# A change to a kernel

A Trainium2 kernel in Tile. Each change is traced through the code before it is run; then its result is given, and at the end why.

## The inputs

From the reference program:

~~~python
D_MODEL = 1024
BATCH = 1
SEQ = 1024
DEPTH = 1
ML_HEADS = 4
ML_DIM = 64
ML_WIDTH = ML_HEADS * ML_DIM
ML_CHUNK = 64
CONV_W = 4
DA_HEADS = 4
DA_QK_DIM = 32
DA_V_DIM = 2 * DA_QK_DIM
DA_WIDTH = DA_HEADS * DA_V_DIM
NSA_HEADS = 8
NSA_GROUPS = 2
NSA_REP = NSA_HEADS // NSA_GROUPS
NSA_DIM = 64
NSA_WIDTH = NSA_HEADS * NSA_DIM
NSA_KV = NSA_GROUPS * NSA_DIM
CMP_BLOCK = 32
CMP_STRIDE = 16
CMP_HIDDEN = 4 * NSA_DIM
SEL_BLOCK = 64
SEL_TOPK = 16
WINDOW = 512
Q_BLOCK = 128
D_MIX = ML_WIDTH + DA_WIDTH + NSA_WIDTH
D_FF = 4 * D_MODEL
EPS = 1e-6
FORCE_SCORE = 1e4
IN_SIZES = (ML_WIDTH, ML_WIDTH, ML_WIDTH, ML_WIDTH, ML_HEADS, ML_HEADS,
            2 * DA_HEADS * DA_QK_DIM, 2 * DA_HEADS * DA_QK_DIM, DA_WIDTH,
            NSA_WIDTH, NSA_KV, NSA_KV, NSA_KV, NSA_KV, NSA_KV, NSA_KV, 3 * NSA_HEADS)
IN_COLS = sum(IN_SIZES)
kernel_name = 'hybrid_mlstm_diffattn_nsa_block'
F32 = jnp.float32
_drawn_inputs = setup_inputs
def setup_inputs(seed: int = 0) -> dict:
    key = jax.random.key(seed)
    ks = jax.random.split(key, 18)
    def nrm(k, shape, scale):
        return jax.random.normal(k, shape, F32) * scale
    x = nrm(ks[0], (BATCH, SEQ, D_MODEL), 1.0)
    norm1 = 1.0 + nrm(ks[1], (DEPTH, D_MODEL), 0.02)
    w_in = nrm(ks[2], (DEPTH, D_MODEL, IN_COLS), D_MODEL ** -0.5)
    ml_conv = nrm(ks[3], (DEPTH, CONV_W, 2 * ML_WIDTH), CONV_W ** -0.5)
    ig_bias = nrm(ks[4], (DEPTH, ML_HEADS), 0.1)
    fg_bias = jnp.linspace(3.0, 6.0, ML_HEADS, dtype=F32)[None, :] + nrm(ks[5], (DEPTH, ML_HEADS), 0.01)
    ml_gate_bias = jnp.concatenate([ig_bias, fg_bias], axis=-1)
    ml_norm = 1.0 + nrm(ks[6], (DEPTH, ML_WIDTH), 0.02)
    da_lambda = nrm(ks[7], (DEPTH, 4, DA_QK_DIM), 0.1)
    da_norm = 1.0 + nrm(ks[8], (DEPTH, DA_WIDTH), 0.02)
    nsa_pe = nrm(ks[9], (DEPTH, 2, CMP_BLOCK, NSA_DIM), 0.1)
    nsa_w1 = nrm(ks[10], (DEPTH, 2, CMP_BLOCK * NSA_DIM, CMP_HIDDEN), (CMP_BLOCK * NSA_DIM) ** -0.5)
    nsa_w2 = nrm(ks[11], (DEPTH, 2, CMP_HIDDEN, NSA_DIM), CMP_HIDDEN ** -0.5)
    w_out = nrm(ks[12], (DEPTH, D_MIX, D_MODEL), D_MIX ** -0.5)
    norm2 = 1.0 + nrm(ks[13], (DEPTH, D_MODEL), 0.02)
    w_ff1 = nrm(ks[14], (DEPTH, D_MODEL, D_FF), D_MODEL ** -0.5)
    w_ff2 = nrm(ks[15], (DEPTH, D_FF, D_MODEL), D_FF ** -0.5)
    final_norm = 1.0 + nrm(ks[16], (D_MODEL,), 0.02)
    return {'x': x, 'norm1': norm1, 'w_in': w_in, 'ml_conv': ml_conv, 'ml_gate_bias': ml_gate_bias,
            'ml_norm': ml_norm, 'da_lambda': da_lambda, 'da_norm': da_norm, 'nsa_pe': nsa_pe,
            'nsa_w1': nsa_w1, 'nsa_w2': nsa_w2, 'w_out': w_out, 'norm2': norm2,
            'w_ff1': w_ff1, 'w_ff2': w_ff2, 'final_norm': final_norm}
def setup_inputs(seed=0):
    import zlib
    import numpy as np
    out = dict(_drawn_inputs(seed))
    spreads = {}
    factors = {'ml_norm': 83.631,
     'da_norm': 110.864,
     'nsa_pe': 38.638,
     'norm2': 12.252,
     'final_norm': 23.56,
     'nsa_w1': 3.465,
     'nsa_w2': 2.956}
    for name, (base, spread) in spreads.items():
        noise = np.random.default_rng([zlib.crc32(name.encode()), seed]).standard_normal(out[name].shape)
        drawn = base * np.exp(spread * noise) if base else spread * noise
        out[name] = jnp.asarray(drawn.astype(out[name].dtype))
    for name, factor in factors.items():
        out[name] = (out[name] * factor).astype(out[name].dtype)
    return out
~~~

## The kernel

This version passes the check below. Parts that the changes do not touch are left out, as marked.

~~~python
import math
from contextlib import ExitStack
import concourse.bass as bass
import concourse.tile as tile
from concourse import mybir
from concourse._compat import with_exitstack
F32 = mybir.dt.float32
F32R = mybir.dt.float32r
BF16 = mybir.dt.bfloat16
AF = mybir.ActivationFunctionType
ALU = mybir.AluOpType
AX = mybir.AxisListType
PSUM = bass.MemoryType.PSUM
P = 128
S = 1024
D = 1024
NT = S // P
KT = D // P
# ... lines 19 to 22 left out
C_MLQ, C_MLK, C_MLV, C_MLO, C_MLI = 0, 256, 512, 768, 1024
C_DAQ, C_DAK, C_DAV = 1032, 1288, 1544
C_NSQ, C_KC, C_VC, C_KS, C_VS, C_KW, C_VW, C_NSG = 1800, 2312, 2440, 2568, 2696, 2824, 2952, 3080
def f32(ap):
    return ap.bitcast(F32)
# ... lines 28 to 49 left out
):
# ... lines 51 to 54 left out
    w_out_r = w_out[0].rearrange("(kt p) c -> p kt c", p=P)
    w1_r = w_ff1[0].rearrange("(kt p) c -> p kt c", p=P)
    w2_r = w_ff2[0].rearrange("(kt p) c -> p kt c", p=P)
    def rows_bc(src, n, off=0):
        return bass.AP(tensor=src.tensor, offset=src.offset + off, ap=[[0, P], [1, n]])
# ... lines 60 to 78 stand in the diff
        total = [sum(c for c, _ in st) / w for st, w in streams]
        while True:
            live = [i for i, (st, _) in enumerate(streams) if pos[i] < len(st)]
            if not live:
                return
            i = min(live, key=lambda z: done[z] / max(total[z], 1e-9))
            c, fn = streams[i][0][pos[i]]
            pos[i] += 1
            done[i] += c
            fn()
    def merged(*streams):
        res = []
        def rec(c, fn):
# ... lines 92 to 99 stand in the diff
        nc.scalar.activation(hi, src, AF.Copy, scale=scale)
        if scale == 1.0:
            nc.vector.tensor_tensor(lo, src, f32(hi), op=ALU.subtract)
        else:
            nc.vector.scalar_tensor_tensor(lo, src, scale, f32(hi), op0=ALU.mult, op1=ALU.subtract)
    ident = const.tile([P, P], F32, name="ident")
# ... lines 106 to 108 left out
    identb = const.tile([P, P], BF16, name="identb")
# ... lines 110 to 118 left out
    def norm_pre(name, xt, g_bc, t):
        junk = unit(f"{name}_j{t}")
        ss = small("n_ss", 1)
        nc.scalar.activation(junk, xt, AF.Square, accum_out=ss)
        r = rstd_of("n", ss, 1, D)
        nc.vector.scalar_tensor_tensor(junk, xt, r[:, 0:1], g_bc, op0=ALU.mult, op1=ALU.mult)
# ... lines 125 to 137 stand in the diff
    hTl = T_tiles("hTl")
    g1 = unit("g1")
    xts = []
# ... lines 141 to 146 left out
    def T_mov(tiles, kt, h):
        return tiles[h][kt // 2][:, kt % 2, :]
    def T_stat(tiles, kt, t):
        tt = t % 4
# ... lines 151 to 158 left out
    mlv = mlstk.enter_context(tc.tile_pool(name="mlv", bufs=1, side="right"))
    vaug = mlv.tile([P, NT, 4, 65], F32, name="vaug", bufs=1)
# ... lines 161 to 163 left out
    with tc.tile_pool(name="wA", bufs=1, side="right") as wA:
# ... lines 165 to 169 left out
        def w_split(name, raw, n, g0=None):
            wh = wA.tile([P, KT, NA], F32R, tag="hi", name=f"{name}_hi", bufs=2)
            wl = wA.tile([P, KT, NA], F32R, tag="lo", name=f"{name}_lo", bufs=2)
            for q in range(2):
                k = slice(4 * q, 4 * q + 4)
                hi_lo(raw[:, k, 0:n], wh[:, k, 0:n], wl[:, k, 0:n])
            if g0 is not None:
                hi_lo(wg[:, :, g0:g0 + 8], wh[:, :, n:n + 8], wl[:, :, n:n + 8])
            return wh, wl
        def w_tok(name, w, t, evac):
            wh, wl = w
            pt = bank_any(f"{name}_p{t}")
            i = 0
            for kt in range(KT):
                for a, b in ((hTh, wh), (hTl, wh), (hTh, wl)):
                    nc.tensor.matmul(pt[:, :NA], T_stat(a, kt, t), b[:, kt, :], start=(i == 0), stop=(i == 23))
                    i += 1
            evac(t, pt)
# ... lines 188 to 204 left out
        xs = [norm_pre("n1", xts[0], g1, 0)]
# ... lines 206 to 214 left out
        for nm, c0, g0, ev in (("pB", C_MLV, 0, evB), ("pC", C_DAV, 8, evC)):
# ... lines 216 to 220 left out
        w = w_split("pD", raw, 256, 16)
        for t in range(NT):
            w_tok("pD", w, t, evD)
# ... lines 224 to 230 stand in the diff
            nc.sync.dma_start(raw, w_in_r[:, :, c0:c0 + P])
            wh = wT.tile([P, KT, P], F32R, tag="hi", name=f"{name}_hi", bufs=2)
            wl = wT.tile([P, KT, P], F32R, tag="lo", name=f"{name}_lo", bufs=2)
            hi_lo(raw, wh, wl)
# ... lines 235 to 241 stand in the diff
                    nc.tensor.matmul(pt, a[:, kt, :], T_mov(b, kt, h), start=(i == 0), stop=(i == 23))
                    i += 1
            evac(h, pt)
        return [(0.1, load), (5.2, lambda: half(0)), (5.2, lambda: half(1))]
    def run(tasks):
        for _, fn in tasks:
            fn()
    def ahead(groups):
        res = []
        for i, g in enumerate(groups):
            if i == 0:
                res.append(g[0])
            if i + 1 < len(groups):
                res.append(groups[i + 1][0])
            res.extend(g[1:])
        return res
# ... lines 258 to 262 left out
    def ml_conv_silu(j):
        zp = unit(f"zp{j}")
        def ev(h, pt):
            nc.scalar.copy(zp[:, 512 * h:512 * h + 512], pt)
            if h == 0:
                return
            cv = unit(f"mlqk{j}")
            nc.vector.tensor_scalar(cv, zp, cw[:, j, 3:4], None, op0=ALU.mult)
            for d in range(1, 4):
                nc.vector.scalar_tensor_tensor(cv[:, d:S], zp[:, 0:S - d], cw[:, j, 3 - d:4 - d], cv[:, d:S],
# ... lines 273 to 279 stand in the diff
        dbg("mlq0", mlq[0]); dbg("mlk1", mlk[1]); dbg("gif", gif.rearrange("p a b -> p (a b)")); dbg("gns", gns.rearrange("p a b -> p (a b)"))
        dbg("dav1", dav[1].rearrange("p a b -> p (a b)"))
    gmix = const.tile([P, 512], F32, name="gmix")
# ... lines 283 to 299 left out
    NR = NT * 4
    identr = mlp.tile([NR, NR], F32R, name="identr", bufs=1)
# ... lines 302 to 313 left out
    nc.vector.tensor_scalar(l_a, fpre, -1.0, None, op0=ALU.mult)
    nc.vector.tensor_tensor(l_a, l_a, fpre, op=ALU.min)
    nc.scalar.activation(l_a, l_a, AF.Exp)
# ... lines 317 to 330 stand in the diff
    nc.vector.tensor_copy(uT, pr[0:NR, P:2 * P])
    cmx = mrow("cmx")
    zrow = mrow("zrow")
    nc.vector.memset(zrow, 0.0)
    nc.vector.tensor_tensor_scan(cmx, zrow, uT, -3.0e38, ALU.add, ALU.max)
# ... lines 336 to 342 stand in the diff
    nc.vector.tensor_copy(g1r, p1[0:1, 0:2 * NR])
    mp = mrow("mp", NR, 1)
    nc.vector.memset(mp, 0.0)
    mrd = mrow("mrd", NR, 1, F32R)
# ... lines 347 to 353 left out
    cm = mrow("cm", dt=F32R)
    nc.vector.tensor_scalar(cm, cmx, mcol[:, 0:1], None, op0=ALU.max)
    cmf = f32(cm)
    nc.vector.tensor_scalar(mcol[:, 1:2], cmf[:, P - 1:P], -1.0, None, op0=ALU.mult)
    er = mrow("er")
    nc.scalar.activation(er, cmf, AF.Exp, bias=mcol[:, 0:1], scale=-1.0)
# ... lines 360 to 366 stand in the diff
    nc.vector.tensor_copy(cols.rearrange("p a c h -> p (a c h)"), pcol[:, 0:3 * NR])
    nc.vector.tensor_scalar(cols[:, 1], cols[:, 1], 0.125, None, op0=ALU.mult)
    nc.vector.tensor_scalar(msk, msk, er[:, P - 1:P], None, op0=ALU.mult)
    nc.tensor.matmul(pcol[:, 128:128 + 2 * NT], par.rearrange("p a m -> p (a m)"), msk, start=True, stop=True)
    slast = mlp.tile([P, NT, 2], F32, name="slast", bufs=1)
    nc.vector.tensor_copy(slast.rearrange("p c j -> p (c j)"), pcol[:, 128:128 + 2 * NT])
    cst = [None]
# ... lines 374 to 397 stand in the diff
            nc.vector.tensor_tensor(kw_, pk[:, 0:256].rearrange("p (h d) -> p h d", h=4),
                                    cols[:, 1, c, :, None].to_broadcast([P, 4, 64]), op=ALU.mult)
        ml_st[c] = Wt, kw_
# ... lines 401 to 436 stand in the diff
        den = small("mlden", 4)
        nc.vector.scalar_tensor_tensor(den, num[:, :, 64], -1.0, num[:, :, 64], op0=ALU.mult, op1=ALU.max)
        nc.vector.tensor_tensor(den, den, cols[:, 2, c, :], op=ALU.max)
# ... lines 440 to 446 left out
        nc.sync.dma_start(yml_d[c * P:(c + 1) * P, :], yv)
    ml_tasks = [(2.0, lambda: ml_a(0))]
    for c in range(NT):
# ... lines 450 to 474 stand in the diff
                raws[nm] = [unit(f"{nm}T{g}") for g in range(2)]
            for g in range(2):
                dst = raws[nm][g]
                r = slice(64 * g, 64 * g + 64)
                eng = nc.scalar.copy if g == 0 else nc.vector.tensor_copy
                eng(dst[0:64, 512 * h:512 * h + 512], pt[r, :])
                if h == 0:
                    eng(dst[64:128, 0:511], pt[r, 1:512])
                else:
                    eng(dst[64:128, 511:1023], pt[r, :])
        return proj_T(nm, c0, ev)
# ... lines 486 to 499 left out
    def compress(v, nm):
        st = {}
        w1v = nsa_w1[0, v].rearrange("(a p) f -> p a f", p=P)
        def part(a4):
# ... lines 504 to 513 left out
            for aa in range(4):
                a = 4 * a4 + aa
                blk = small("blk", 2 * NCB)
                for g in range(2):
                    src = raws[nm][g].rearrange("p (c s) -> p c s", s=16)
# ... lines 519 to 522 left out
        def fin():
# ... lines 524 to 539 left out
            po = bank(f"cmpo{nm}", tag="ot")
# ... lines 541 to 552 left out
            else:
                for g in range(2):
                    for m in range(2):
                        nc.tensor.matmul(po[0:NCB, g * 64:(g + 1) * 64],
                                         hid[:, m * 2 * NCB + g * NCB:m * 2 * NCB + (g + 1) * NCB],
                                         w2c[:, 1, m, :], start=(m == 0), stop=(m == 1))
                for r in range(2):
                    nc.vector.tensor_scalar(vcs[64 * r:64 * r + NCB, r].rearrange("p g d -> p (g d)"),
# ... lines 561 to 571 stand in the diff
    mlstk.close()
    mdiag = const.tile([P, P], BF16, name="mdiag")
    nc.gpsimd.memset(mdiag, 0.0)
    nc.gpsimd.affine_select(out=mdiag, in_=mdiag, compare_op=ALU.is_ge, fill=NEG, base=0,
# ... lines 576 to 587 left out
    wk = wstk.enter_context(tc.tile_pool(name="wk", bufs=2, side="right"))
    yda = [unit(f"yda{i}", (P, 4, 256)) for i in range(2)]
    nlam = const.tile([P, 1], F32, name="nlam")
    def da_lam():
# ... lines 592 to 596 left out
        nc.vector.tensor_tensor(lp, l4[:, 0:4:2, :], l4[:, 1:4:2, :], op=ALU.mult)
        lam_s = small("lam_s", 2, bufs=1)
        nc.vector.tensor_reduce(lam_s, lp, axis=AX.X, op=ALU.add)
        nc.scalar.activation(lam_s, lam_s, AF.Exp)
        nc.vector.tensor_tensor(nlam, lam_s[:, 1:2], lam_s[:, 0:1], op=ALU.subtract)
# ... lines 602 to 628 stand in the diff
        qs = slice(qt * P, (qt + 1) * P)
# ... lines 630 to 650 stand in the diff
        nc.vector.reciprocal(cf, dens[:, 1:2])
        nc.vector.scalar_tensor_tensor(cf, cf, dens[:, 0:1], nlam, op0=ALU.mult, op1=ALU.mult)
        nc.vector.scalar_tensor_tensor(ps_[0][:, :kl], ps_[1][:, :kl], cf[:, 0:1], ps_[0][:, :kl],
                                       op0=ALU.mult, op1=ALU.add)
        st["att"].append(ps_[0])
# ... lines 656 to 662 stand in the diff
            for k in range(n):
                nc.tensor.transpose(pt[:, k * P:(k + 1) * P], st["att"][hh][:, (k0 + k) * P:(k0 + k + 1) * P], ident)
            a_ = wk.tile([P, 512], F32, tag="dPT", name=f"daPT{j}_{qt}_{k0}_{hh}", bufs=3)
            nc.scalar.copy(a_[:, :n * P], pt[:, :n * P])
            aT.append(a_)
        for k in range(n):
            kt = k0 + k
            for hh in range(2):
                h = 2 * j + hh
                nc.tensor.matmul(st["po"][64 * hh:64 * hh + 64, 0:P], dav[kt // 4][:, kt % 4, h * 64:(h + 1) * 64],
                                 aT[hh][:, k * P:(k + 1) * P], start=(kt == 0), stop=(kt == qt))
    def da_fin(j, qt, st):
        po = st["po"]
# ... lines 676 to 686 left out
    for j in range(2):
        for qt in range(NT):
            st = {}
            sc_t = [(0.12 * (qt + 1) + 0.2, lambda j=j, qt=qt, hh=hh, st=st: da_score(j, qt, hh, st)) for hh in range(2)]
            if j == 1 and qt == 0:
                sc_t.insert(0, (0.1, lambda: da_stack(1)))
            da_tasks += sc_t if prev is None else merged((sc_t, 1.0), (prev, 1.0))
# ... lines 694 to 734 stand in the diff
    def ns_cmp(qt):
        st = ns_st[qt]
        gt = gns[:, qt, :].rearrange("p (h b) -> p h b", b=3)
        sps = bank(f"nsc{qt}")
# ... lines 739 to 741 left out
            nc.tensor.matmul(o, st["QS"][:, h, :], kcs_h[:, g, :], start=True, stop=False)
            nc.tensor.matmul(o, st["QS"][:, h, :], kcs_l[:, g, :], start=False, stop=False)
# ... lines 744 to 749 left out
        for h in range(8):
            nc.scalar.activation(pc[:, h, :], sps[:, h * 64:(h + 1) * 64], AF.Exp, bias=nmc[:, h:h + 1],
                                 accum_out=dn[:, h:h + 1])
# ... lines 753 to 756 left out
        pt = bank(f"nscT{qt}")
# ... lines 758 to 761 left out
        py = bank(f"nscy{qt}")
# ... lines 763 to 769 left out
    def ns_max(qt):
        st = ns_st[qt]
        tasks = []
        for bi, br in enumerate(("s", "w")):
            k0, nk = ns_range(br, qt)
            kl = nk * P
            for pi, off in enumerate(range(0, kl, 512)):
                w = min(512, kl - off)
# ... lines 778 to 784 stand in the diff
                        if br == "w" and qt >= 4 and off == 0:
                            seq.append((identb, mtail, o, o + P))
                        if off + w == kl:
                            seq.append((identb, mdiag, o + w - P, o + w))
                        for z, (a, b, c0, c1) in enumerate(seq):
                            nc.tensor.matmul(mx_[:, c0:c1], a, b, start=(z == 0), stop=(z == len(seq) - 1))
                    n = len(hs)
                    dst = (st["nm"] if pi == 0 else st["nm2"])[:, 8 * bi + h0:8 * bi + h0 + n]
# ... lines 793 to 799 left out
        def rows():
            pt = bank(f"nsr{qt}")
            nc.tensor.transpose(pt[0:16, 0:P], st["nm"], ident)
# ... lines 803 to 808 left out
    def ns_attn(qt):
        st = ns_st[qt]
        units = [(bi, br, k) for bi, br in enumerate(("s", "w")) for k in range(ns_range(br, qt)[1])]
        tasks = []
# ... lines 813 to 825 stand in the diff
                                        pattern=[[0, 8], [1, P]], channel_multiplier=-1)
            if br == "w" and qt >= 4 and k == 0:
                nc.gpsimd.affine_select(out=pv, in_=pv, compare_op=ALU.is_gt, fill=0.0, base=0,
                                        pattern=[[0, 8], [-1, P]], channel_multiplier=1)
            st["p", br, k] = pT
        def pv_(bi, br, k):
            k0, nk = ns_range(br, qt)
            kt = k0 + k
# ... lines 834 to 840 stand in the diff
            if nk == 1:
# ... lines 842 to 851 stand in the diff
                st["oT", br] = oT
        for i, u in enumerate(units):
            tasks.append((0.9, lambda u=u: score(*u)))
            if i > 0:
                tasks.append((0.9, lambda u=units[i - 1]: pv_(*u)))
        tasks.append((0.9, lambda u=units[-1]: pv_(*u)))
        return tasks
    def ns_fin(qt):
        st = ns_st[qt]
        gt = gns[:, qt, :].rearrange("p (g r b) -> p g r b", g=2, b=3)
        pd = bank(f"nsd{qt}")
        for i, (br, g) in enumerate((b, g) for b in ("s", "w") for g in range(2)):
            nc.tensor.matmul(pd[32 * i:32 * i + 32, :], ones32, st["acc", br][:, g, :], start=True, stop=True)
        dsb = wk.tile([P, 4, P], F32, tag="tmp", name=f"dsb{qt}", bufs=2)
        nc.scalar.copy(dsb.rearrange("p r q -> p (r q)"), pd)
        pt = bank(f"nsdT{qt}", (P, 4, P))
        for r in range(4):
            nc.tensor.transpose(pt[:, r, :], dsb[:, r, :], ident)
        cf = st["cf"][:, 0:16].rearrange("p (b g r) -> p b g r", b=2, g=2)
        nc.vector.reciprocal(cf, pt.rearrange("p r (b g z) -> p b g r z", b=2, g=2)[:, :, :, :, 0])
        for bi in range(2):
            nc.vector.tensor_tensor(cf[:, bi], cf[:, bi], gt[:, :, :, 1 + bi], op=ALU.mult)
        y = ynsu[qt // 2][:, qt % 2, :]
        for bi, br in enumerate(("s", "w")):
            pt = bank(f"nsy{br}{qt}", (P, 4, P))
            for r in range(4):
                nc.tensor.transpose(pt[:, r, :], st["oT", br][:, r, :], ident)
            tmp = wk.tile([P, 2, 4, 64], F32, tag="tmp", name=f"ytmp{br}{qt}", bufs=2)
            nc.vector.tensor_tensor(tmp, pt.rearrange("p r (g d) -> p g r d", g=2),
                                    cf[:, bi, :, :, None].to_broadcast([P, 2, 4, 64]), op=ALU.mult)
# ... lines 882 to 893 stand in the diff
    mTh, mTl = [], []
    yml = [unit(f"ymlb{i}", (P, 4, 256)) for i in range(2)]
    for i in range(2):
        nc.sync.dma_start(yml[i], yml_d[i * 512:(i + 1) * 512, :].rearrange("(t p) c -> p t c", p=P))
    for qt in range(NT):
# ... lines 899 to 905 stand in the diff
                else:
                    src = ynsu[qt // 2][:, qt % 2, k * P:(k + 1) * P]
                nc.tensor.transpose(pt[:, k, :], src, ident)
            hi_lo(pt, hi[:, 4 * q:4 * q + 4, :], lo[:, 4 * q:4 * q + 4, :])
# ... lines 910 to 915 left out
    with tc.tile_pool(name="wo", bufs=1, side="right") as wop:
        woh, wol = [], []
        for kt in range(KT):
# ... lines 919 to 927 left out
        for t in range(NT):
            nc.sync.dma_start(x2[t], x[t * P:(t + 1) * P, :])
        for t in range(NT):
            for n in range(2):
                ns_ = slice(512 * n, 512 * n + 512)
                pt = bank_any(f"wo{n}{t}")
                i = 0
                for kt in range(KT):
                    for a, b in ((mTh, woh), (mTl, woh), (mTh, wol)):
                        nc.tensor.matmul(pt, a[t][:, kt, :], b[kt][:, ns_], start=(i == 0), stop=(i == 23))
                        i += 1
                nc.vector.tensor_tensor(x2[t][:, ns_], x2[t][:, ns_], pt, op=ALU.add)
# ... lines 940 to 945 left out
            xs = norm_pre("n2", x2[t], g2, t)
# ... lines 947 to 950 left out
    def ff_load(c):
        fs = slice(c * FC, (c + 1) * FC)
        r1 = [ffp.tile([P, 4, FC], F32, tag="raw", name=f"f1r{c}_{i}", bufs=4) for i in range(2)]
        res = []
# ... lines 955 to 961 left out
    def ff_load2(c):
        res = []
        for i in range(2):
# ... lines 965 to 969 left out
            res.append((a, b))
        return res
    def ff1(c, w):
        res = []
# ... lines 974 to 991 stand in the diff
            res.append((ah, al))
        return res
    def ff2(c, act, w):
        for t in range(NT):
            ts_ = slice(t * P, (t + 1) * P)
            for n in range(2):
                ns_ = slice(512 * n, 512 * n + 512)
                pt = bank_any(f"ff2_{c}_{t}_{n}")
                i = 0
                for k in range(2):
                    for a, b in ((0, 0), (1, 0), (0, 1)):
                        nc.tensor.matmul(pt, act[k][a][:, ts_], w[k][b][:, ns_], start=(i == 0), stop=(i == 5))
                        i += 1
                nc.vector.tensor_tensor(x2[t][:, ns_], x2[t][:, ns_], pt, op=ALU.add)
# ... lines 1006 to 1029 left out
def kernel(**inputs):
# ... lines 1031 to 1037 left out
    for name in _INS:
        a = _np.ascontiguousarray(inputs[name])
        arrays[f"in_{name}_dram"] = a
        args.append(nc.dram_tensor(f"in_{name}_dram", a.shape, _mybir.dt.from_np(a.dtype), kind="ExternalInput").ap())
    for i, (shape, dtype) in enumerate(_OUTS):
        dt = _mybir.dt.from_np(_np.dtype(dtype))
        args.append(nc.dram_tensor(f"out_{i}_dram", shape, dt, kind="ExternalOutput").ap())
# ... lines 1045 to 1048 left out
~~~

## The check

Each version is built for the chip and then run in the instruction-level simulator with its race detector on. The run must end, and the outputs must be finite and agree with the reference within bounds. A version can fail by a data race, a semaphore race, a deadlock, NaN or inf, wrong values, a read of memory that it has not written, or a refusal by the build. The simulator fills memory that was never written with NaN and refuses most reads of bytes that still belong to an earlier tile. Tile gives a tile its slot at its first write; tiles of one tag take their slots in the order in which the code first writes them, while other ready work may be reordered; a deadlock over slots is found when the kernel is built. The race detector takes semaphore waits and drains, with what follows from them, as order. Queue order serves between TensorE's matmuls and transposes, except in the row-tile case below; on another engine it does not order a compute instruction's write after an earlier compute instruction's read, whatever the distance. It also counts as data races, when nothing orders them, two engines on one PSUM bank and 32-partition quadrant, reads included; two matmuls from different row tiles of one tiling mode into one bank and quadrant; and two Pool instructions in which different Q7 cores both read or both write the same 16 partitions, the cores being counted from each operand's start partition. A wait on an engine's compute instruction covers its earlier compute instructions. Most reads of SBUF or PSUM bytes last written under another tensor's name are refused, padding included.

## Change 1, to the kernel above

~~~diff
--- before.py
+++ after.py
@@ -60,19 +60,19 @@
     const = ctx.enter_context(tc.tile_pool(name="const", bufs=1))
     sm = ctx.enter_context(tc.tile_pool(name="sm", bufs=3))
     up = ctx.enter_context(tc.tile_pool(name="up", bufs=33))
-    mm = ctx.enter_context(tc.tile_pool(name="mm", bufs=4, space=PSUM))
-    sc = ctx.enter_context(tc.tile_pool(name="sc", bufs=2, space=PSUM))
+    mm = ctx.enter_context(tc.tile_pool(name="mm", bufs=6, space=PSUM))
     dr = ctx.enter_context(tc.tile_pool(name="dr", bufs=1, space=bass.MemoryType.DRAM))
     yml_d = dr.tile([S, 256], F32, name="yml_d")
-    da1_d = dr.tile([2, P, S], F32, name="da1_d")
+    da_d = dr.tile([2, 2, 2, P, S], F32, name="da_d")
+    nq_d = dr.tile([2, 4, P, S], F32, name="nq_d")
     def unit(name, shape=(P, 1024), dt=F32):
         return up.tile(list(shape), dt, tag="u", name=name)
-    def bank(name, shape=(P, 512), tag="mm"):
-        return mm.tile(list(shape), F32, tag=tag, name=name, bufs=2 if tag == "mm" else 1)
+    def bank(name, shape=(P, 512), tag="b"):
+        return mm.tile(list(shape), F32, tag=tag, name=name, bufs=3 if tag in ("b", "st") else 1)
     turn = [0]
-    def bank_any(name):
-        turn[0] = (turn[0] + 1) % 4
-        return bank(name, tag=("mm", "mx", "mm", "ot")[turn[0]])
+    def bank_any(name, shape=(P, 512)):
+        turn[0] ^= 1
+        return bank(name, shape, ("b", "st")[turn[0]])
     def merge(*streams):
         done = [0.0] * len(streams)
         pos = [0] * len(streams)
@@ -92,8 +92,6 @@
             return c, (lambda: res.append((c, fn)))
         merge(*[([rec(c, fn) for c, fn in st], w) for st, w in streams])
         return res
-    def bank2(name, shape=(P, 1024)):
-        return sc.tile(list(shape), F32, tag="sc", name=name)
     def small(name, n, dt=F32, p=P, bufs=None):
         return sm.tile([p, n], dt, tag=name, name=name, bufs=bufs)
     def hi_lo(src, hi, lo, scale=1.0):
@@ -125,13 +123,15 @@
         return junk
     def norm_post(name, xs, dst_hi, dst_lo, t):
         h, tt = t // 4, t % 4
-        pt = bank2(f"{name}_pt{t}", (P, KT, P))
-        for kt in range(KT):
-            nc.tensor.transpose(pt[:, kt, :], xs[:, kt * P:(kt + 1) * P], ident)
-        for q in range(4):
-            hi = dst_hi[h][q][:, :, tt * P:(tt + 1) * P]
-            lo = dst_lo[h][q][:, :, tt * P:(tt + 1) * P]
-            hi_lo(pt[:, 2 * q:2 * q + 2, :], hi, lo)
+        for z in range(2):
+            pt = bank_any(f"{name}_pt{t}_{z}", (P, 4, P))
+            for k in range(4):
+                kt = 4 * z + k
+                nc.tensor.transpose(pt[:, k, :], xs[:, kt * P:(kt + 1) * P], ident)
+            for u in range(2):
+                hi = dst_hi[h][2 * z + u][:, :, tt * P:(tt + 1) * P]
+                lo = dst_lo[h][2 * z + u][:, :, tt * P:(tt + 1) * P]
+                hi_lo(pt[:, 2 * u:2 * u + 2, :], hi, lo)
     def T_tiles(name):
         return [[unit(f"{name}{h}_{q}", (P, 2, 512), F32R) for q in range(4)] for h in range(2)]
     hTh = T_tiles("hTh")
@@ -224,7 +224,7 @@
     nc.scalar.activation(gns, gns, AF.Sigmoid)
     mlp = mlstk.enter_context(tc.tile_pool(name="mlp", bufs=2, side="right"))
     wT = mlstk.enter_context(tc.tile_pool(name="wT", bufs=2, side="right"))
-    def proj_T(name, c0, evac, any_bank=False):
+    def proj_T(name, c0, evac):
         st = {}
         def load():
             raw = wT.tile([P, KT, P], F32, tag="raw", name=f"{name}_raw", bufs=2)
@@ -235,7 +235,7 @@
             st["w"] = wh, wl
         def half(h):
             wh, wl = st["w"]
-            pt = bank_any(f"{name}_p{h}") if any_bank else bank(f"{name}_p{h}")
+            pt = bank_any(f"{name}_p{h}")
             i = 0
             for kt in range(KT):
                 for a, b in ((wh, hTh), (wl, hTh), (wh, hTl)):
@@ -273,7 +273,7 @@
                                                op0=ALU.mult, op1=ALU.add)
             nc.scalar.activation(cv, cv, AF.Silu)
             mlqk.append(cv)
-        return proj_T(f"pml{j}", C_MLQ + P * j, ev, True)
+        return proj_T(f"pml{j}", C_MLQ + P * j, ev)
     run(ahead([ml_conv_silu(j) for j in range(4)]))
     mlq, mlk = mlqk[:2], mlqk[2:]
     if dbg:
@@ -317,14 +317,14 @@
     nc.scalar.activation(l_a, l_a, AF.Ln, bias=1.0)
     nc.vector.tensor_scalar(logf, fpre, 0.0, None, op0=ALU.min)
     nc.vector.tensor_tensor(logf, logf, l_a, op=ALU.subtract)
-    pb_ = bank("mlb", tag="ot")
+    pb_ = bank("mlb")
     nc.tensor.matmul(pb_[:, 0:NR], tri, logf.rearrange("p c h -> p (c h)"), start=True, stop=True)
     bu = mlp.tile([P, 2, NT, 4], F32, name="bu", bufs=1)
     nc.vector.tensor_copy(bu[:, 0].rearrange("p c h -> p (c h)"), pb_[:, 0:NR])
     nc.vector.tensor_tensor(bu[:, 1], ipre, bu[:, 0], op=ALU.subtract)
     u_t = bu[:, 1]
     bT, uT = mrow("bT"), mrow("uT")
-    pr = bank("mlr", tag="mx")
+    pr = bank("mlr")
     nc.tensor.transpose(pr[0:NR, 0:P], bu[:, 0].rearrange("p c h -> p (c h)"), ident)
     nc.tensor.transpose(pr[0:NR, P:2 * P], bu[:, 1].rearrange("p c h -> p (c h)"), ident)
     nc.vector.tensor_copy(bT, pr[0:NR, 0:P])
@@ -336,7 +336,7 @@
     gl = mrow("gl", 2)
     nc.vector.tensor_copy(gl[:, 0:1], bT[:, P - 1:P])
     nc.vector.tensor_copy(gl[:, 1:2], cmx[:, P - 1:P])
-    p1 = bank("mlp1", tag="ot")
+    p1 = bank("mlp1")
     nc.tensor.transpose(p1[0:1, 0:NR], gl[:, 0:1], ident[0:NR, 0:NR])
     nc.tensor.transpose(p1[0:1, NR:2 * NR], gl[:, 1:2], ident[0:NR, 0:NR])
     g1r = mrow("g1r", 2 * NR, 1)
@@ -360,7 +360,7 @@
     nc.scalar.activation(uT, uT, AF.Exp, bias=mcol[:, 1:2])
     nc.vector.tensor_tensor(bT, bT, cmf, op=ALU.add)
     nc.scalar.activation(bT, bT, AF.Exp, scale=-1.0)
-    pcol = bank("mlcol", tag="mx")
+    pcol = bank("mlcol")
     for i, rows in enumerate((er, uT, bT)):
         nc.tensor.transpose(pcol[:, i * NR:(i + 1) * NR], rows, ident[0:NR, 0:NR])
     cols = mlp.tile([P, 3, NT, 4], F32, name="cols", bufs=1)
@@ -374,24 +374,25 @@
     ml_st = {}
     def ml_a(c):
         ck = slice(c * P, (c + 1) * P)
-        pa = bank2(f"mla{c}", (P, 2, 4, P))
+        pa = [bank_any(f"mla{c}_{a}", (P, 4, P)) for a in range(2)]
         for h in range(4):
-            nc.tensor.matmul(pa[:, h % 2, 2 + h // 2, :], identr[:, 4 * c + h:4 * c + h + 1].to_broadcast([NR, P]), cm,
+            nc.tensor.matmul(pa[h % 2][:, 2 + h // 2, :], identr[:, 4 * c + h:4 * c + h + 1].to_broadcast([NR, P]), cm,
                              start=True, stop=True)
         for h in range(4):
             r = slice(64 * (h % 2), 64 * (h % 2) + 64)
-            nc.tensor.matmul(pa[:, h % 2, h // 2, :], mlk[h // 2][r, ck], mlq[h // 2][r, ck], start=True, stop=True)
+            nc.tensor.matmul(pa[h % 2][:, h // 2, :], mlk[h // 2][r, ck], mlq[h // 2][r, ck], start=True, stop=True)
         Et = mlp.tile([P, 2, 2, P], F32, tag="E", name=f"E{c}", bufs=2)
         for h in range(4):
-            nc.scalar.activation(Et[:, h % 2, h // 2, :], pa[:, h % 2, 2 + h // 2, :], AF.Exp,
+            nc.scalar.activation(Et[:, h % 2, h // 2, :], pa[h % 2][:, 2 + h // 2, :], AF.Exp,
                                  bias=u_t[:, c, h:h + 1], scale=-1.0)
         nc.gpsimd.affine_select(out=Et, in_=Et, compare_op=ALU.is_ge, fill=0.0, base=0,
                                 pattern=[[0, 2], [0, 2], [1, P]], channel_multiplier=-1)
         Wt = mlp.tile([P, 2, 2, P], F32, tag="W", name=f"W{c}", bufs=2)
-        nc.vector.scalar_tensor_tensor(Wt, pa[:, :, 0:2, :], 0.125, Et, op0=ALU.mult, op1=ALU.mult)
+        for a in range(2):
+            nc.vector.scalar_tensor_tensor(Wt[:, a], pa[a][:, 0:2, :], 0.125, Et[:, a], op0=ALU.mult, op1=ALU.mult)
         kw_ = None
         if c < NT - 1:
-            pk = bank(f"mlkt{c}", tag="mx")
+            pk = bank(f"mlkt{c}")
             for j in range(2):
                 nc.tensor.transpose(pk[:, j * P:(j + 1) * P], mlk[j][:, ck], ident)
             kw_ = mlp.tile([P, 4, 64], F32, tag="kw", name=f"kw{c}", bufs=2)
@@ -401,36 +402,35 @@
     def ml_b(c):
         ck = slice(c * P, (c + 1) * P)
         Wt, kw_ = ml_st.pop(c)
-        pn = bank2(f"mln{c}")
+        pn = [bank_any(f"mln{c}_{a}") for a in range(2)]
         if c < NT - 1:
             for h in range(4):
                 r0 = 64 * (h % 2)
-                o = 512 + 65 * (h // 2)
-                nc.tensor.matmul(pn[r0:r0 + 64, o:o + 65], kw_[:, h, :], vaug[:, c, h, :], start=True, stop=True)
+                o = 65 * (h // 2)
+                nc.tensor.matmul(pn[1][r0:r0 + 64, o:o + 65], kw_[:, h, :], vaug[:, c, h, :], start=True, stop=True)
         for h in range(4):
-            nc.tensor.matmul(pn[:, h * 65:(h + 1) * 65], Wt[:, h % 2, h // 2, :], vaug[:, c, h, :], start=True, stop=True)
+            nc.tensor.matmul(pn[0][:, h * 65:(h + 1) * 65], Wt[:, h % 2, h // 2, :], vaug[:, c, h, :], start=True, stop=True)
         if c > 0:
             for h in range(4):
                 r = slice(64 * (h % 2), 64 * (h % 2) + 64)
-                o = 512 * (h % 2) + 260 + 65 * (h // 2)
-                nc.tensor.matmul(pn[:, o:o + 65], mlq[h // 2][r, ck], cst[0][r, h // 2, :], start=True, stop=True)
+                o = 260 + 65 * (h // 2)
+                nc.tensor.matmul(pn[h % 2][:, o:o + 65], mlq[h // 2][r, ck], cst[0][r, h // 2, :], start=True, stop=True)
         if c < NT - 1:
             Cn = mlp.tile([P, 2, 65], F32, tag="C", name=f"C{c}", bufs=2)
             for j in range(2):
-                o = 512 + 65 * j
+                o = 65 * j
                 if c == 0:
-                    nc.vector.tensor_copy(Cn[:, j, :], pn[:, o:o + 65])
+                    nc.vector.tensor_copy(Cn[:, j, :], pn[1][:, o:o + 65])
                 else:
-                    nc.vector.scalar_tensor_tensor(Cn[:, j, :], cst[0][:, j, :], slast[:, c, j:j + 1], pn[:, o:o + 65],
+                    nc.vector.scalar_tensor_tensor(Cn[:, j, :], cst[0][:, j, :], slast[:, c, j:j + 1], pn[1][:, o:o + 65],
                                                    op0=ALU.mult, op1=ALU.add)
             cst[0] = Cn
         num = mlp.tile([P, 4, 65], F32, tag="num", name=f"num{c}", bufs=2)
-        intra = pn[:, 0:260].rearrange("p (h d) -> p h d", h=4)
+        intra = pn[0][:, 0:260].rearrange("p (h d) -> p h d", h=4)
         if c > 0:
-            inter = pn.rearrange("p (a x) -> p a x", a=2)[:, :, 260:390].rearrange("p a (j d) -> p a j d", j=2)
-            e_in = cols[:, 0, c, :].rearrange("p (j a) -> p a j", a=2)[:, :, :, None]
-            nc.vector.tensor_tensor(num.rearrange("p (j a) d -> p a j d", a=2), inter,
-                                    e_in.to_broadcast([P, 2, 2, 65]), op=ALU.mult)
+            for a in range(2):
+                nc.vector.tensor_tensor(num[:, a:4:2, :], pn[a][:, 260:390].rearrange("p (j d) -> p j d", j=2),
+                                        cols[:, 0, c, a:4:2, None].to_broadcast([P, 2, 65]), op=ALU.mult)
             nc.vector.tensor_tensor(num, num, intra, op=ALU.add)
         else:
             nc.vector.tensor_copy(num, intra)
@@ -450,25 +450,35 @@
         if c + 1 < NT:
             ml_tasks.append((2.0, lambda c=c: ml_a(c + 1)))
         ml_tasks.append((2.2, lambda c=c: ml_b(c)))
-    def proj_raw(nm, c0):
+    def proj_staged(nm, c0, dst, scale):
         d = {}
         def ev(h, pt):
             if h == 0:
-                d["u"] = raws[nm] = unit(nm)
-            nc.scalar.copy(d["u"][:, 512 * h:512 * h + 512], pt)
-            if h == 1 and nm in ("daq1", "dak1"):
-                nc.sync.dma_start(da1_d[("daq1", "dak1").index(nm)], d["u"])
+                d["h"], d["l"] = unit(nm + "_sh", dt=F32R), unit(nm + "_sl", dt=F32R)
+            hs = slice(512 * h, 512 * h + 512)
+            hi_lo(pt, d["h"][:, hs], d["l"][:, hs], scale)
+            if h == 1:
+                nc.sync.dma_start(dst(0), f32(d["h"]))
+                nc.sync.dma_start(dst(1), f32(d["l"]))
         return proj_T(nm, c0, ev)
+    KH, KL = {}, {}
+    def proj_keys(br, c0):
+        bi = "sw".index(br)
+        def ev(h, pt):
+            if h == 0:
+                for g in range(2):
+                    KH[br, g] = unit(f"KH{br}{g}", dt=F32R)
+                    KL[br, g] = unit(f"KL{br}{g}", dt=F32R)
+                    nc.gpsimd.tensor_copy(KL[br, g][64:96, :], ident[64:96, 64 + bi:65 + bi].to_broadcast([32, S]))
+            hs = slice(512 * h, 512 * h + 512)
+            for g in range(2):
+                r = slice(64 * g, 64 * g + 64)
+                o = slice(64 - 64 * g, 128 - 64 * g)
+                nc.scalar.copy(KH[br, g][r, hs], pt[r, :])
+                nc.scalar.copy(KH[br, g][o, hs], pt[r, :])
+                nc.vector.tensor_tensor(KL[br, g][0:64, hs], pt[r, :], f32(KH[br, g][r, hs]), op=ALU.subtract)
+        return proj_T("k" + br, c0, ev)
     raws = {}
-    nsqr = []
-    def proj_nsq(j):
-        def ev(h, pt):
-            if j == 0:
-                nsqr.extend(unit(f"nsq{2 * h + i}", (P, 2, 4, P)) for i in range(2))
-            for i in range(2):
-                nc.scalar.activation(nsqr[2 * h + i][:, :, j, :],
-                                     pt[:, 256 * i:256 * i + 256].rearrange("p (t q) -> p t q", t=2), AF.Copy, scale=0.125)
-        return proj_T(f"pnsq{j}", C_NSQ + P * j, ev)
     def proj_cmp(nm, c0):
         def ev(h, pt):
             if h == 0:
@@ -561,11 +571,14 @@
                                             po[0:NCB, 0:P], 0.5, None, op0=ALU.mult)
         return [(1.8, lambda a4=a4: part(a4)) for a4 in range(4)] + [(0.5, fin)]
     cmp_setup()
-    tk = ahead([proj_cmp("kc", C_KC), proj_cmp("vc", C_VC), proj_raw("daq0", C_DAQ), proj_raw("dak0", C_DAK),
-                proj_raw("ks", C_KS), proj_raw("kw", C_KW), proj_raw("daq1", C_DAQ + P), proj_raw("dak1", C_DAK + P)]
-               + [proj_nsq(j) for j in range(4)])
-    tk = tk[:7] + merged((tk[7:13], 1.0), (compress(0, "kc") + compress(1, "vc"), 1.0)) + tk[13:]
-    merge((tk, 1.0), (ml_tasks, 1.25))
+    groups = [proj_cmp("kc", C_KC), proj_cmp("vc", C_VC)]
+    groups += [proj_staged(f"da{n}{j}", c0 + P * j, lambda z, n=n, j=j: da_d["qk".index(n), j, z],
+                           32.0 ** -0.5 if n == "q" else 1.0) for j in range(2) for n, c0 in (("q", C_DAQ), ("k", C_DAK))]
+    groups += [proj_staged(f"nq{j}", C_NSQ + P * j, lambda z, j=j: nq_d[z, j], 0.125) for j in range(4)]
+    groups += [proj_keys("s", C_KS), proj_keys("w", C_KW)]
+    tk = ahead(groups)
+    tk = tk[:7] + merged((tk[7:16], 1.0), (compress(0, "kc") + compress(1, "vc"), 1.0)) + tk[16:]
+    merge((tk, 1.0), (ml_tasks, 1.2))
     if dbg:
         for i in range(2):
             dbg(f"yml{i}", yml[i].rearrange("p a b -> p (a b)"))
@@ -602,27 +615,15 @@
         nc.vector.tensor_scalar(nlam, nlam, -LAM_INIT, None, op0=ALU.add)
     dqk = {}
     def da_stack(j):
-        qh = unit(f"dqh{j}", dt=F32R)
-        ql = unit(f"dql{j}", dt=F32R)
-        kh = unit(f"dkh{j}", dt=F32R)
-        kl = unit(f"dkl{j}", dt=F32R)
-        if j == 0:
-            q_, k_ = raws["daq0"], raws["dak0"]
-        else:
-            q_, k_ = unit("daq1b"), unit("dak1b")
-            nc.sync.dma_start(q_, da1_d[0])
-            nc.sync.dma_start(k_, da1_d[1])
-        nc.vector.tensor_scalar(q_, q_, 32.0 ** -0.5, None, op0=ALU.mult)
-        hi_lo(q_, qh, ql)
-        hi_lo(k_, kh, kl)
         for jj in range(4):
             Q = unit(f"dQ{j}{jj}", dt=F32R)
             K = unit(f"dK{j}{jj}", dt=F32R)
-            r = slice(32 * jj, 32 * jj + 32)
-            for i in range(4):
-                d = slice(32 * i, 32 * i + 32)
-                nc.sync.dma_start(f32(Q[d, :]), f32((qh if i % 2 == 0 else ql)[r, :]))
-                nc.sync.dma_start(f32(K[d, :]), f32((kh if i < 2 else kl)[r, :]))
+            for b in range(2):
+                rows = slice(64 * b, 64 * b + 64)
+                for T, n, z, step in ((Q, 0, 0, P * S), (K, 1, b, 0)):
+                    src = da_d[n, j, z, 32 * jj:32 * jj + 32, :]
+                    nc.sync.dma_start(f32(T[rows]), bass.AP(tensor=src.tensor, offset=src.offset,
+                                                            ap=[[step, 2], [S, 32], [1, S]]))
             dqk[4 * j + jj] = Q, K
     def da_score(j, qt, hh, st):
         kl = P * (qt + 1)
@@ -630,21 +631,30 @@
         if hh == 0:
             st["rden"] = small("da_rden", 2, bufs=4)
             st["att"] = []
-        dens = small("da_den", 2, bufs=4)
+        dens = small("da_den", 4, bufs=4)
         ps_ = []
         for m in range(2):
             mp_ = 4 * j + 2 * hh + m
             Q, K = dqk[mp_]
-            s_ = bank2(f"das{mp_}_{qt}")
-            for n0 in range(0, kl, 512):
+            nm = small("da_nm", 2, bufs=8)
+            s_ = []
+            for z, n0 in enumerate(range(0, kl, 512)):
                 n1 = min(n0 + 512, kl)
-                nc.tensor.matmul(s_[:, n0:n1], Q[:, qs], K[:, n0:n1], start=True, stop=(n1 < kl))
-            nc.tensor.matmul(s_[:, kl - P:kl], identb, mdiag, start=False, stop=True)
-            nm = small("da_nm", 1, bufs=8)
-            nc.vector.tensor_reduce(nm, s_[:, :kl], axis=AX.X, op=ALU.max, negate=True)
+                b = bank(f"das{mp_}_{qt}_{z}")
+                nc.tensor.matmul(b[:, 0:n1 - n0], Q[:, qs], K[:, n0:n1], start=True, stop=(n1 < kl))
+                if n1 == kl:
+                    nc.tensor.matmul(b[:, n1 - n0 - P:n1 - n0], identb, mdiag, start=False, stop=True)
+                nc.vector.tensor_reduce(nm[:, z:z + 1], b[:, 0:n1 - n0], axis=AX.X, op=ALU.max, negate=True)
+                s_.append((b, n0, n1))
+            if len(s_) == 2:
+                nc.vector.tensor_tensor(nm[:, 0:1], nm[:, 0:1], nm[:, 1:2], op=ALU.min)
             p_ = wk.tile([P, S], F32, tag="dP", name=f"dap{mp_}_{qt}", bufs=5)
-            nc.scalar.activation(p_[:, :kl], s_[:, :kl], AF.Exp, bias=nm[:, 0:1], accum_out=dens[:, m:m + 1])
+            for z, (b, n0, n1) in enumerate(s_):
+                nc.scalar.activation(p_[:, n0:n1], b[:, 0:n1 - n0], AF.Exp, bias=nm[:, 0:1],
+                                     accum_out=dens[:, 2 * z + m:2 * z + m + 1])
             ps_.append(p_)
+        if kl > 512:
+            nc.vector.tensor_tensor(dens[:, 0:2], dens[:, 0:2], dens[:, 2:4], op=ALU.add)
         rden = st["rden"]
         nc.vector.reciprocal(rden[:, hh:hh + 1], dens[:, 0:1])
         cf = small("da_cf", 1, bufs=4)
@@ -656,7 +666,7 @@
     def da_pv(j, qt, k0, st):
         n = min(4, qt + 1 - k0)
         if k0 == 0:
-            st["po"] = bank(f"dao{j}_{qt}", tag="mm")
+            st["po"] = bank(f"dao{j}_{qt}", tag="po")
         aT = []
         for hh in range(2):
             pt = bank(f"daT{j}_{qt}_{k0}_{hh}")
@@ -694,41 +704,19 @@
             prev = [(0.44 * min(4, qt + 1 - k0), lambda j=j, qt=qt, k0=k0, st=st: da_pv(j, qt, k0, st))
                     for k0 in range(0, qt + 1, 4)] + [(0.1, lambda j=j, qt=qt, st=st: da_fin(j, qt, st))]
     da_tasks += prev
-    KH, KL = {}, {}
-    def ns_keys():
-        for bi, br in enumerate(("s", "w")):
-            src = raws["k" + br]
-            H = unit(f"nkh{br}", dt=F32R)
-            L = unit(f"nkl{br}", dt=F32R)
-            hi_lo(src, H, L)
-            for g in range(2):
-                kh = unit(f"KH{br}{g}", dt=F32R)
-                kl_ = unit(f"KL{br}{g}", dt=F32R)
-                r = slice(64 * g, 64 * g + 64)
-                nc.sync.dma_start(f32(kh[0:64, :]), f32(H[r, :]))
-                nc.sync.dma_start(f32(kh[64:128, :]), f32(H[r, :]))
-                nc.sync.dma_start(f32(kl_[0:64, :]), f32(L[r, :]))
-                nc.vector.tensor_copy(kl_[64:96, :], ident[64:96, 64 + bi:65 + bi].to_broadcast([32, S]))
-                KH[br, g], KL[br, g] = kh, kl_
     ynsu = []
     ns_st = [dict() for _ in range(NT)]
     def ns_q(qt):
         st = ns_st[qt]
         if qt % 2 == 0:
             ynsu.append(unit(f"yns{qt // 2}", (P, 2, 512)))
-        src = nsqr[qt // 2][:, qt % 2]
-        H = wk.tile([P, 4, P], F32R, tag="qh", name=f"nqh{qt}", bufs=1)
-        L = wk.tile([P, 4, P], F32R, tag="ql", name=f"nql{qt}", bufs=1)
-        hi_lo(src, H, L)
-        QS = unit(f"QS{qt}", (P, 4, 2, P), F32R)
-        M2 = unit(f"M2{qt}", (P, 4, 2, P), F32R)
-        for r in range(2):
-            rr = slice(64 * r, 64 * r + 64)
-            nc.sync.dma_start(f32(QS[0:64, :, r, :]), f32(H[rr]))
-            nc.sync.dma_start(f32(QS[64:128, :, r, :]), f32(L[rr]))
-            nc.sync.dma_start(f32(M2[0:64, :, r, :]), f32(H[rr]))
-        st["QS"] = QS.rearrange("p j r q -> p (j r) q")
-        st["M2"] = M2.rearrange("p j r q -> p (j r) q")
+        QS = unit(f"QS{qt}", (P, 8, P), F32R)
+        M2 = unit(f"M2{qt}", (P, 8, P), F32R)
+        for dst, z in ((QS[0:64], 0), (QS[64:128], 1), (M2[0:64], 0)):
+            src = nq_d[z, 0, :, qt * P:(qt + 1) * P]
+            nc.sync.dma_start(f32(dst), bass.AP(tensor=src.tensor, offset=src.offset,
+                                                ap=[[S, 64], [64 * S, 8], [1, P]]))
+        st["QS"], st["M2"] = QS, M2
         st["nm"] = small("ns_nm", 16, bufs=2)
         st["nm2"] = small("ns_nm2", 16, bufs=2)
         st["cf"] = small("ns_cf", 24, bufs=3)
@@ -778,7 +766,7 @@
                 nb = 512 // w
                 def piece(h0, bi=bi, br=br, pi=pi, off=off, w=w, nb=nb, k0=k0, kl=kl):
                     hs = range(h0, min(8, h0 + nb))
-                    mx_ = bank(f"nsm{br}{qt}_{off}_{h0}", tag="mx")
+                    mx_ = bank(f"nsm{br}{qt}_{off}_{h0}")
                     for i, h in enumerate(hs):
                         o = i * w
                         seq = [(st["QS"][:, h, :], KH[br, h // 4][:, k0 * P + off:k0 * P + off + w], o, o + w)]
@@ -813,13 +801,13 @@
         def score(bi, br, k):
             k0, nk = ns_range(br, qt)
             ks = slice((k0 + k) * P, (k0 + k + 1) * P)
-            s_ = bank2(f"nst{br}{qt}_{k}", (P, 2, 512))
+            pT = wk.tile([P, 2, 512], F32, tag="PT", name=f"nsp{br}{qt}_{k}", bufs=3)
             for g in range(2):
                 gs = slice(4 * g, 4 * g + 4)
-                nc.tensor.matmul(s_[:, g, :], KH[br, g][:, ks], st["QS"][:, gs, :], start=True, stop=False)
-                nc.tensor.matmul(s_[:, g, :], KL[br, g][0:66, ks], st["M2"][0:66, gs, :], start=False, stop=True)
-            pT = wk.tile([P, 2, 512], F32, tag="PT", name=f"nsp{br}{qt}_{k}", bufs=3)
-            nc.scalar.activation(pT, s_, AF.Exp)
+                s_ = bank(f"nst{br}{qt}_{k}_{g}", tag="st")
+                nc.tensor.matmul(s_, KL[br, g][0:66, ks], st["M2"][0:66, gs, :], start=True, stop=False)
+                nc.tensor.matmul(s_, KH[br, g][:, ks], st["QS"][:, gs, :], start=False, stop=True)
+                nc.scalar.activation(pT[:, g, :], s_, AF.Exp)
             pv = pT.rearrange("p g (r q) -> p (g r) q", r=4)
             if k == nk - 1:
                 nc.gpsimd.affine_select(out=pv, in_=pv, compare_op=ALU.is_ge, fill=0.0, base=0,
@@ -834,7 +822,7 @@
             pT = st["p", br, k]
             if k == 0:
                 st["o", br] = bank(f"nso{br}{qt}", tag="ot")
-            for g in range(2):
+            for g in (1, 0):
                 c0 = P * bi + 64 * g
                 nc.tensor.matmul(st["o", br][64 * g:64 * g + 64, :], vsw[kt // 4][:, kt % 4, c0:c0 + 64], pT[:, g, :],
                                  start=(k == 0), stop=(k == nk - 1))
@@ -842,10 +830,13 @@
                 st["acc", br] = pT
             elif k == 1:
                 acc = wk.tile([P, 2, 512], F32, tag="acc", name=f"acc{br}{qt}", bufs=2)
-                nc.gpsimd.tensor_tensor(acc, st["p", br, 0], pT, op=ALU.add)
+                nc.gpsimd.tensor_tensor(acc[:, 0], st["p", br, 0][:, 0], pT[:, 0], op=ALU.add)
+                nc.vector.tensor_tensor(acc[:, 1], st["p", br, 0][:, 1], pT[:, 1], op=ALU.add)
                 st["acc", br] = acc
             elif k > 1:
-                nc.gpsimd.tensor_tensor(st["acc", br], st["acc", br], pT, op=ALU.add)
+                acc = st["acc", br]
+                nc.gpsimd.tensor_tensor(acc[:, 0], acc[:, 0], pT[:, 0], op=ALU.add)
+                nc.vector.tensor_tensor(acc[:, 1], acc[:, 1], pT[:, 1], op=ALU.add)
             if k == nk - 1:
                 oT = wk.tile([P, 4, P], F32, tag="nsoT", name=f"nsoT{br}{qt}", bufs=2)
                 nc.scalar.copy(oT.rearrange("p r q -> p (r q)"), st["o", br])
@@ -882,12 +873,11 @@
             nc.gpsimd.tensor_tensor(y, y, tmp.rearrange("p g r d -> p (g r d)"), op=ALU.add)
         if dbg and qt in (0, 5, 7):
             dbg(f"yns{qt}", y)
-    ns_keys()
     ns_tasks = ns_max(0)
     for qt in range(NT):
         cur = ns_attn(qt)
         if qt > 0:
-            cur.insert(min(6, len(cur)), (3.0, lambda qt=qt: ns_fin(qt - 1)))
+            cur.insert(min(6, len(cur)) if qt > 1 else 0, (3.0, lambda qt=qt: ns_fin(qt - 1)))
         ns_tasks += merged((cur, 1.0), (ns_max(qt + 1), 1.0)) if qt + 1 < NT else cur
     ns_tasks.append((3.0, lambda: ns_fin(NT - 1)))
     merge((ns_tasks, 1.0), (da_tasks, 1.0))
@@ -899,7 +889,7 @@
         hi = unit(f"mTh{qt}", (P, KT, P), F32R)
         lo = unit(f"mTl{qt}", (P, KT, P), F32R)
         for q in range(2):
-            pt = bank(f"mT{qt}_{q}", (P, 4, P))
+            pt = bank_any(f"mT{qt}_{q}", (P, 4, P))
             for k in range(4):
                 if q == 0:
                     src = (yml if k < 2 else yda)[qt // 4][:, qt % 4, (k % 2) * P:(k % 2 + 1) * P]
@@ -974,18 +964,17 @@
         for m in range(2):
             ah = unit(f"ah{c}_{m}", dt=F32R)
             al = unit(f"al{c}_{m}", dt=F32R)
-            pt = bank2(f"ff1_{c}_{m}")
             for h in range(2):
+                pt = bank_any(f"ff1_{c}_{m}_{h}")
                 i = 0
                 for kt in range(KT):
                     wh, wl = (w[kt // 4][z][:, kt % 4, m * P:(m + 1) * P] for z in range(2))
                     for a, b in ((wh, h2h), (wl, h2h), (wh, h2l)):
-                        nc.tensor.matmul(pt[:, 512 * h:512 * h + 512], a, T_mov(b, kt, h), start=(i == 0), stop=(i == 23))
+                        nc.tensor.matmul(pt, a, T_mov(b, kt, h), start=(i == 0), stop=(i == 23))
                         i += 1
-            for h in range(2):
                 hs = slice(512 * h, 512 * h + 512)
                 r_ = ffp.tile([P, 512], F32, tag="fr", name=f"fr{c}{m}{h}", bufs=3)
-                nc.scalar.activation(r_, pt[:, hs], AF.Relu)
+                nc.scalar.activation(r_, pt, AF.Relu)
                 nc.scalar.activation(ah[:, hs], r_, AF.Square)
                 nc.vector.tensor_tensor(r_, r_, r_, op=ALU.mult)
                 nc.vector.tensor_tensor(al[:, hs], r_, f32(ah[:, hs]), op=ALU.subtract)
~~~

### Trace

1. Diff, in order.
 - Pools: `sc` removed; `mm` has tags `b` and `st` (3 each), `po` and `ot` (1 each). DRAM `da1_d` becomes `da_d`, and `nq_d` is new. `bank_any` alternates `b`/`st`.
 - `norm_post`: two one-bank tiles. `proj_T` always uses `bank_any`.
 - mLSTM setup: banks on tag `b`.
 - `ml_a`/`ml_b`: one two-bank tile becomes two tiles.
 - `proj_raw`/`proj_nsq` become `proj_staged` (hi/lo to DRAM) and `proj_keys` (writes `KH`/`KL`). The task list changes.
 - `da_stack`: reads `da_d` through hand-built patterns. `da_score`: one bank per 512 columns, partial maxima and sums. `po` tag.
 - `ns_keys` removed; `ns_q` reads `nq_d`. `nsm` moves to `b`.
 - `score`: one `st` bank per group, product order swapped. `pv_`: group order swapped, `acc` split over Pool and Vector.
 - `ns_fin(0)` inserted at 0; `mT` and `ff1` on `bank_any`.

2. Does PSUM fit? The old pools held mm 2 + mx 1 + ot 1 + sc 2×2 = 8 banks; the new ones hold 3+3+1+1 = 8. The Trainium skill's PSUM page gives 8 banks per partition. No printed new line uses `mx`, `mm` or `sc`. Whether a left-out line does cannot be seen. The count is exactly full and legal.

3. `norm_post`: z=1, u=0 takes `pt[:, 0:2]`, that is kt 4 and 5, into `dst_hi[h][2]`; z=1, u=1 takes kt 6 and 7 into index 3. Before, q=2 took kt 4,5. Identical.

4. `ml_a`: could row tiles meet in one bank? Scores for h=0,2 read rows 0-63 and write `pa[0]`; h=1,3 read rows 64-127 and write `pa[1]`. The 32-row broadcast matmuls all start at row 0. The two 64-row tiles stay in separate banks. `Wt[:, a] = pa[a][:, 0:2] * Et[:, a]` preserves the layout.

5. `ml_b`, trips c=0, 3, 7.
 - c=0: `pn[1]` gets the state in 0:130 and `pn[0]` gets intra 0:260; Cn copies `pn[1][:, 0:65]` and 65:130.
 - c=3: inter adds columns 260:390 in both, with head h=2j+a in `pn[a]` at 260+65j. `num[:, a:4:2]` picks heads a and a+2, and `cols[..., a:4:2]` the same.
 - c=7: no state, and `pn[1]` holds only inter, which is all that is read from it.
 `start=True` on a later group clears bits and not data, as the PSUM page says, and no group there spans several matmuls. Every read column is written.

6. Staging: `hi_lo(pt, hi, lo, scale)` gives hi = round(scale·x), lo = scale·x − hi. Query scale 32^-0.5, key 1, nsa 0.125, as before. The DMAs run at h==1, after both halves. Lambdas bind n and j by default. Both targets are [P, S], so shapes agree.

7. `da_stack` addressing. For Q with b=0 the base is `da_d[0, j, 0, 32jj]` with steps [P*S,2],[S,32],[1,S]: partitions 0-31 hi, 32-63 lo. b=1 repeats this. K with b=0 has z=0 and step 0, so 0-63 are hi twice; b=1 gives lo twice. The old loops gave Q hi/lo/hi/lo and K hi/hi/lo/lo. The four products match. The repeat is on the source, not on the destination.
 Is the shape legal? The destination is [64, 1024], the source [2, 32, 1024]: 65536 elements each, in the same order. No printed rule demands equal ranks, though a builder check on it cannot be excluded.

8. Is the read of `da_d` ordered after its write? The source pattern carries `tensor=src.tensor` of the DRAM tile, so accesses name the same tensor. `rows_bc` uses this form on inputs; on a tile written by the kernel it is new. Tracking by tensor and range gives the wait. This is a residual risk, with no printed line breaking it.

9. `ns_q`: the source for partition d, head h is d·S + h·64·S + qt·P. The staged row of head h=2j+r is at j·P·S + (64r+d)·S, and P = 128 = 2·64, so they agree. QS rows 0-63 hi, 64-127 lo; M2 rows 0-63 hi. M2 rows 64-65 come from the left-out part of `rows`, on an unchanged (P, 8, P) view.

10. `proj_keys`. g=0: r = 0:64, o = 64:128; g=1: r = 64:128, o = 0:64. Both halves of KH hold the hi part. KL[0:64] takes PSUM `pt[r]` minus SBUF `KH[r]`, one PSUM input, legal for Vector. Pool writes KL[64:96] from `ident`, SBUF to SBUF, no PSUM. `score` reads KL 0:66 only, so 96-127 is never read. Every byte read is written under its own name.

11. Unit slots, 33. hTh and hTl take 16, mlqk 4, `o_sb` 2, and `dav`, `vsw` presumably 2 each: 26. The four kc/vc tiles make 30; staging pairs leave through DMAs that wait on nothing later. `ahead` gives 36 tasks; compress is merged into 7:16, before the keys. Then the 8 keys follow: the last four are first written after the last reads of `hTh[0]` and `hTl[0]`, which give back 8 slots, and staged pairs drain first. In attention: 4 + 8 keys + 8 Q/K + 4 to 6 QS/M2 + 4 yns + 2 yda = 30 to 32. `da_stack(1)` follows all j=0 scores, so its 8 slots come from the released ones. The printed tiles fit, though narrowly; compress's own buffers are unseen.

12. `da_score`. kl=128: one bank, one Exp, dens 0 and 1. kl=640: bank z=0 has 512 columns; z=1 has 128, with the mask on 0:128. `nm` holds negated maxima, so min is the negated overall maximum. Sums go to columns m and 2+m, added when kl > 512. kl=1024: z=1 spans 512 columns and the mask hits 384:512. With three `b` slots, the fourth bank waits for the Exp of m=0, which needs m=0's reductions and a `dP` slot, but no result of m=1. No cycle. `po` is freed by `da_fin` before the next k0=0.

13. `score` and `pv_`. Sum order only changes; start is now on the KL product and stop on KH. The swapped g writes partitions 64-127 first, and the zero region is per quadrant, so neither group clears the other. `acc[:, 0]` on Pool and `acc[:, 1]` on Vector are disjoint bytes; each Vector op's SBUF inputs start in one quadrant. The Pool operands all start at partition 0.

14. PT slots, 3. At qt=0 both branches have nk=1, so two stay as `acc` until `ns_fin(0)`. At qt=1 the second score needs one back; `ns_fin(0)` now precedes it and depends only on qt=0 results. This closes a potential wait cycle.

15. `ff1` and `mT`: each half fills its own 512-column bank and is evacuated from that same `pt`; indices are unchanged.

16. Forecast: indices, banks, first writers and slot order hold. The riskiest new access is the hand-built read of `da_d`/`nq_d`, closed by `tensor=src.tensor` with an offset taken from the slice; behind it stand the rank mismatch in `da_stack` and the tight unit pool. A pass is expected.

Verdict before the run: it passes the check (chance of passing: 76 in 100).

### Result

The version passed the check.

## Why change 1 passed

A near version deadlocked:

~~~text
DeadlockException: Deadlock detected!
Tile nsps1_1_3586 (needed by I-3590, InstActivation from kernel.py::826) is waiting for a slot of tag 'PT' of pool 'wk' (bufs=3); all of that tag's slots are held by nsps0_0_3323, nsps1_0_3553, nspw0_0_3396.
Tile nsmw2_0_7_3713 (needed by I-3714, InstMatmult from kernel.py::794) is waiting for a slot of tag 'b' of pool 'mm' (bufs=6); all of that tag's slots are held by nsts1_1_0_3587, nsts1_1_1_3591, nstw1_0_0_3664, nstw1_0_1_3668, nstw1_1_0_3704, nstw1_1_1_3708.
If the tiles on a line above must be live at the same time, raise bufs= for their tag or give some of them another tag.
  line 1050, in kernel: with _tile.TileContext(nc) as tc:
~~~

From that version to this one (the hunks that bear on the fault; 12 others are left out):

~~~diff
--- before.py
+++ after.py
@@ -69,5 +69,9 @@
         return up.tile(list(shape), dt, tag="u", name=name)
     def bank(name, shape=(P, 512), tag="b"):
-        return mm.tile(list(shape), F32, tag=tag, name=name, bufs=6 if tag == "b" else 1)
+        return mm.tile(list(shape), F32, tag=tag, name=name, bufs=3 if tag in ("b", "st") else 1)
+    turn = [0]
+    def bank_any(name, shape=(P, 512)):
+        turn[0] ^= 1
+        return bank(name, shape, ("b", "st")[turn[0]])
     def merge(*streams):
         done = [0.0] * len(streams)
@@ -821,5 +805,5 @@
             for g in range(2):
                 gs = slice(4 * g, 4 * g + 4)
-                s_ = bank(f"nst{br}{qt}_{k}_{g}")
+                s_ = bank(f"nst{br}{qt}_{k}_{g}", tag="st")
                 nc.tensor.matmul(s_, KL[br, g][0:66, ks], st["M2"][0:66, gs, :], start=True, stop=False)
                 nc.tensor.matmul(s_, KH[br, g][:, ks], st["QS"][:, gs, :], start=False, stop=True)
@@ -894,5 +878,5 @@
         cur = ns_attn(qt)
         if qt > 0:
-            cur.insert(min(6, len(cur)), (3.0, lambda qt=qt: ns_fin(qt - 1)))
+            cur.insert(min(6, len(cur)) if qt > 1 else 0, (3.0, lambda qt=qt: ns_fin(qt - 1)))
         ns_tasks += merged((cur, 1.0), (ns_max(qt + 1), 1.0)) if qt + 1 < NT else cur
     ns_tasks.append((3.0, lambda: ns_fin(NT - 1)))
~~~

The narrow place is the turn from `qt=0` to `qt=1` on tag `PT` (`bufs=3`). With one key block per branch, `st["acc", br] = pT` keeps `nsps0_0` and `nspw0_0` alive until `ns_fin(0)` multiplies them by `ones32`. `nsps1_0` lives until the `k == 1` adds, which also need `nsps1_1`. That fills all three slots, exactly the holders named in the message.

In the near version `cur.insert(min(6, len(cur)), ...)` put `ns_fin(0)` after six of the eight tasks, so behind the score of `nsps1_1`. Its first PSUM tile, `pd = bank(f"nsd{qt}")`, used tag `b`. The message shows all six `b` slots held by `nst...1_...` tiles, whose Exps wait for `PT`, with `nsmw2_0_7` waiting for `b`. `nsd0` comes after `nstw1_1_1` in code order and so stood behind it, which closes the cycle.

The passing version cuts this twice. `if qt > 1 else 0` makes `ns_fin(0)` the first task of `qt=1`, so `nsd0` is requested before any score tile of that block. `tag="st"` keeps score tiles off `b`. Either cut alone is not run. The deciding rule, first writes in code order within a tag, comes from the stated check. The holders come from the message.

On a chip. No chip run of this version is shown, and a pass in the simulator leaves that open.

The trace in hindsight. Step 14 decided it: it found the two `acc` tiles, the three `PT` slots and the moved `ns_fin(0)`. Its words "depends only on qt=0 results" are true of the data but leave out the slots. `ns_fin(0)` also needs tag `b` slots for `nsd0`, `nsdT0` and the `nsy` tiles, and in the near version the score tiles of `qt=1` held all six. The trace therefore missed the PSUM half and the role of `tag="st"`.

Step 16 ranked the hand-built DRAM read as riskiest, while the near run failed over slots. The pass settles, for the checker, the ordering doubt of step 8, the unequal ranks of step 7 and the unit count of step 11. Step 11 rested on a guess ("presumably") for `dav` and `vsw`, and on unseen buffers of `compress`. Step 14 took one block per branch at `qt=0` from the left-out `ns_range`; the message agrees.

To carry over. When score tiles and the finishing step's tiles share a PSUM tag, or the finishing step is moved, list who holds each SBUF slot at the first block boundary and check that the step which frees them can get its own PSUM slot before the tiles waiting on it.
